# A change to a kernel

A Trainium2 kernel in Tile for eight cores. Each change is traced through the code before it is run; then its result is given, and at the end why.

## The inputs

From the reference program:

~~~python
D_MODEL = 1024
BATCH = 1
SEQ = 512
DEPTH = 2
MLA_HEADS = 8
MLA_NOPE = 64
MLA_ROPE = 32
MLA_V = 64
MLA_Q_RANK = 768
MLA_KV_RANK = 256
DSA_HEADS = 4
DSA_DIM = 64
IDX_HEADS = 8
IDX_DIM = 32
DSA_TOPK_MAX = 256
RET_HEADS = 4
RET_DK = 64
RET_DV = 64
RET_CHUNK = 128
D_FF = 4 * D_MODEL
ROPE_THETA = 10000.0
EPS = 1e-6
Q_BLOCK = 128
MIX_WIDTH = MLA_HEADS * MLA_V + DSA_HEADS * DSA_DIM + RET_HEADS * RET_DV
MLA_COLS = (MLA_Q_RANK, MLA_KV_RANK, MLA_ROPE)
DSA_COLS = (DSA_HEADS * DSA_DIM, DSA_DIM, DSA_DIM, IDX_HEADS * IDX_DIM, IDX_DIM, IDX_HEADS)
RET_COLS = (RET_HEADS * RET_DK, RET_HEADS * RET_DK, RET_HEADS * RET_DV, RET_HEADS * RET_DV)
SPLITS = MLA_COLS + DSA_COLS + RET_COLS
IN_WIDTH = sum(SPLITS)
kernel_name = 'hymba_mla_dsa_retention_block'
_drawn_inputs = setup_float32
def setup_float32(seed: int = 0) -> dict:
    key = jax.random.key(0)
    ks = jax.random.split(key, 16)
    def nrm(k, shape, scale):
        return jax.random.normal(k, shape, jnp.float32) * scale
    def gain(k, shape):
        return 1.0 + 0.05 * jax.random.normal(k, shape, jnp.float32)
    return {
        'x': nrm(ks[0], (BATCH, SEQ, D_MODEL), 1.0),
        'g_mix': gain(ks[1], (DEPTH, D_MODEL)),
        'w_in': nrm(ks[2], (DEPTH, D_MODEL, IN_WIDTH), D_MODEL ** -0.5),
        'g_q': gain(ks[3], (DEPTH, MLA_Q_RANK)),
        'w_uq': nrm(ks[4], (DEPTH, MLA_Q_RANK, MLA_HEADS * (MLA_NOPE + MLA_ROPE)), MLA_Q_RANK ** -0.5),
        'g_kv': gain(ks[5], (DEPTH, MLA_KV_RANK)),
        'w_ukv': nrm(ks[6], (DEPTH, MLA_KV_RANK, MLA_HEADS * (MLA_NOPE + MLA_V)), MLA_KV_RANK ** -0.5),
        'g_ret': gain(ks[7], (DEPTH, RET_HEADS * RET_DV)),
        'w_out': nrm(ks[8], (DEPTH, MIX_WIDTH, D_MODEL), MIX_WIDTH ** -0.5),
        'g_mlp': gain(ks[9], (DEPTH, D_MODEL)),
        'w_ff1': nrm(ks[10], (DEPTH, D_MODEL, D_FF), D_MODEL ** -0.5),
        'w_ff2': nrm(ks[11], (DEPTH, D_FF, D_MODEL), D_FF ** -0.5),
        'g_final': gain(ks[12], (D_MODEL,)),
    }
def setup_float32(seed=0):
    import zlib
    import numpy as np
    out = dict(_drawn_inputs(seed))
    spreads = {}
    factors = {'g_q': 8.0, 'g_kv': 3.972, 'g_ret': 2.814}
    for name, (base, spread) in spreads.items():
        noise = np.random.default_rng([zlib.crc32(name.encode()), seed]).standard_normal(out[name].shape)
        drawn = base * np.exp(spread * noise) if base else spread * noise
        out[name] = __import__('jax').numpy.asarray(drawn.astype(out[name].dtype))
    for name, factor in factors.items():
        out[name] = (out[name] * factor).astype(out[name].dtype)
    return out
def setup_inputs():
    return {k: jnp.asarray(v).astype(jnp.bfloat16) for k, v in setup_float32(0).items()}
~~~

## The kernel

This version passes the check below. Lines that stand in the diff are not repeated here, as marked.

~~~python
import numpy as np
import ml_dtypes
import concourse.bass as bass
from concourse import mybir
F32 = mybir.dt.float32
F16 = mybir.dt.float16
BF = mybir.dt.bfloat16
ALU = mybir.AluOpType
AF = mybir.ActivationFunctionType
AX = mybir.AxisListType
GROUPS = [list(range(8))]
NEG = -1.0e30
PICKED = -3.0e38
EPS = 1e-6
SEQ = 512
OWN = 64
def input_shard_spec():
    ring = ("core_a", "core_b", "hbm")
    return {
        "x": (None, ring, None),
        "w_ff1": (None, None, ring),
        "w_ff2": (None, ring, None),
    }
def _tables():
    pos = np.arange(SEQ, dtype=np.float64)
    def cs(dim):
        inv = 10000.0 ** (-np.arange(0, dim, 2, dtype=np.float32).astype(np.float64) / dim)
        ang = (pos[None, :].astype(np.float32) * inv[:, None].astype(np.float32)).astype(np.float64)
        c, s = np.cos(ang), np.sin(ang)
        return np.concatenate([c, c], 0), np.concatenate([-s, s], 0)
    c32, s32 = cs(32)
    c64, s64 = cs(64)
    z = np.zeros_like(c32)
    rope = np.stack([
        np.concatenate([c32] * 4), np.concatenate([s32] * 4),
        np.concatenate([c64] * 2), np.concatenate([s64] * 2),
        np.concatenate([z, c32] * 2), np.concatenate([z, s32] * 2),
    ], 1)
    rope = rope.reshape(128, 6, 8, OWN).transpose(2, 0, 1, 3).astype(np.float32)
    key = np.arange(SEQ)
    mask = np.zeros((8, 128, SEQ), np.float32)
    decay = np.zeros((8, 128, 4, 4, OWN), np.float32)
    lg = np.log1p(-np.exp2(-5.0 - np.arange(4)))
    for c in range(8):
        q = 64 * c + np.arange(OWN)
        m = np.where(key[None, :] <= q[:, None], 0.0, NEG)
        mask[c] = np.concatenate([m, m], 0)
        rel = q[None, None, :] - key.reshape(4, 128).T[:, :, None]
        d = np.where(rel[:, :, None, :] >= 0,
                     np.exp(np.maximum(rel, 0)[:, :, None, :] * lg[None, None, :, None]), 0.0)
        decay[c] = d / 8.0
    p = np.arange(128)
    swap32 = np.zeros((128, 128), np.float32)
    swap32[p, (p // 32) * 32 + (p % 32 + 16) % 32] = 1
# ... lines 55 to 66 stand in the diff
    nc = tc.nc
    out = outs[0]
# ... lines 69 to 78 stand in the diff
            tc.psum_pool(name="ps", bufs=8) as pp, \
            tc.tile_pool(name="dram", bufs=2, space=bass.MemoryType.DRAM) as dp:
        def ps(shape, dt=F32, name="pb"):
            return pp.tile(shape, dt, name=name, tag="bank")
        x2 = cp.tile([128, 512], F32, name="x2")
        xb = cp.tile([128, 512], BF, name="xb")
        for h in range(2):
            nc.sync.dma_start(out=xb[64 * h:64 * h + 64, :], in_=ins["x"][0, :, 512 * h:512 * h + 512])
# ... lines 87 to 94 stand in the diff
        gr = cp.tile([52, 128], BF, name="gr")
        for nm, a, n in (("g_mix", 0, 16), ("g_mlp", 16, 16), ("g_q", 32, 12), ("g_kv", 44, 4), ("g_ret", 48, 4)):
            nc.gpsimd.dma_start(out=gr[a:a + n, :], in_=ins[nm].rearrange("l (k p) -> (l k) p", p=128))
        rope = cp.tile([128, 6, OWN], F32, name="rope")
        nc.sync.dma_start(out=rope[:], in_=tabs["rope"][bass.ds(pid, 1)].rearrange("c p a b -> (c p) a b"))
        V.tensor_copy(x2[:], xb[:])
        gT = cp.tile([128, 52], F32, name="gT")
# ... lines 102 to 132 stand in the diff
        def rstd_of(src, n, shape, name):
            v = kp.tile(shape, F32, name=name + "v")
            A.activation(v[:], src, AF.Ln, bias=epsc[:], scale=1.0 / n)
            r = kp.tile(shape, F32, name=name + "r")
            A.activation(r[:], v[:], AF.Exp, scale=-0.5)
            return r
        def row_rstd():
            junk = kp.tile([128, 512], F16, name="sqj")
# ... lines 141 to 147 stand in the diff
            hn = kp.tile([128, 512], F16, name="hn")
            V.tensor_scalar(hn[:], x2[:], r[:, 0:1], None, op0=ALU.mult)
            tp = ps([128, 4, 128], F16)
# ... lines 151 to 160 stand in the diff
            s = rope[:, tab + 1, :].unsqueeze(1).to_broadcast([128, nb, OWN])
            xs = kp.tile([128, nb, OWN], F16, name=name + "x", tag="ropex")
            A.copy(xs[:], src)
            y = ps([128, nb, OWN])
            PE.matmul(y[:], lhsT=swap, rhs=xs[:], start=True, stop=True)
            t1 = kp.tile([128, nb, OWN], F32, name=name + "1", tag="rope1")
# ... lines 167 to 178 stand in the diff
                t, base = parts[nm]
                return t[:, k, a - base:b - base]
            hT = norm_T(8 * l, F16, "hT")
            def proj(dst, nm, a, b, pos=None):
                for k in range(8):
                    PE.matmul(dst, lhsT=wcol(nm, k, a, b), rhs=hT[:, k, :], start=(k == 0), stop=(k == 7),
                              tile_position=pos)
            pA = ps([128, 3, OWN])
            for g in range(4):
                proj(pA[32 * g:32 * g + 32, 0, :], "A", 1696, 1728, (0, 32 * g))
            for m in range(2):
                proj(pA[:, 1 + m, :], "A", 1440 + 128 * m, 1568 + 128 * m)
# ... lines 191 to 197 stand in the diff
                    PE.matmul(pw[64 * hh:64 * hh + 64, :], lhsT=hT[:, k, :], rhs=wcol("A", k, 1728, 1736),
                              start=(k == 0), stop=(k == 7), tile_position=(0, 64 * hh))
            wi = kp.tile([128, 4], F32, name="wi")
            for hh in range(2):
                V.tensor_scalar(wi[64 * hh:64 * hh + 64, :],
                                pw[64 * hh:64 * hh + 64, :].rearrange("p (t e) -> p t e", e=2)[:, :, hh],
# ... lines 204 to 210 stand in the diff
            for hh in range(2):
                proj(pB[64 * hh:64 * hh + 64, 2, :], "B", 992, 1056, (0, 64 * hh))
            kvo = ap.tile([128, 3, OWN], F16, name="kvo")
            rope_T(pB[:, 2:3, :], 1, 4, swap32, kvo[:, 2:3, :], "rk")
            sq = kp.tile([128, 2, OWN], BF, name="sqkv")
            A.activation(sq[:], pB[:, 0:2, :], AF.Square)
            pS = ps([128, OWN])
            for m in range(2):
                PE.matmul(pS[:], lhsT=onesb, rhs=sq[:, m, :], start=(m == 0), stop=(m == 1))
            rkv = rstd_of(pS[:], 256.0, [128, OWN], "rkv")
            for m in range(2):
# ... lines 222 to 228 stand in the diff
            for t in range(4):
                pI = ps([128, SEQ])
                for hh in range(2):
                    hd = 2 * t + hh
                    r0 = 32 * (hd % 4)
                    PE.matmul(pI[64 * hh:64 * hh + 64, :], lhsT=idx[r0:r0 + 32, 1 + hd // 4, :], rhs=kif[r0:r0 + 32, :],
                              start=True, stop=True, tile_position=(r0, 64 * hh))
                if t % 2:
# ... lines 237 to 254 stand in the diff
            for m in range(2):
                proj(pC[:, 1 + m, :], "C", 1992 + 128 * m, 2120 + 128 * m)
                proj(pC[:, 3 + m, :], "B", 1056 + 128 * m, 1184 + 128 * m)
                proj(pC[:, 5 + m, :], "C", 1736 + 128 * m, 1864 + 128 * m)
# ... lines 259 to 265 stand in the diff
                PE.matmul(pV[:, 0:64], lhsT=hT[:, k, :], rhs=wcol("B", k, 1376, 1440), start=(k == 0), stop=(k == 7))
            for k in range(8):
                PE.matmul(pV[:, 64:320], lhsT=hT[:, k, :], rhs=wcol("C", k, 2248, 2504), start=(k == 0), stop=(k == 7))
# ... lines 269 to 277 stand in the diff
            sq2 = kp.tile([128, 6, OWN], BF, name="sqq")
            A.activation(sq2[:], pQ[:], AF.Square)
            cqg = kp.tile([128, 6, OWN], F32, name="cqg")
            V.tensor_tensor(cqg[:], pQ[:], gT[:, 32 + 6 * l:38 + 6 * l].unsqueeze(2).to_broadcast([128, 6, OWN]), op=ALU.mult)
            pS2 = ps([128, OWN])
            for m in range(6):
# ... lines 284 to 290 stand in the diff
                hh, t = hd % 2, hd // 2
                for k in range(6):
                    PE.matmul(pN[64 * hh:64 * hh + 64, t, :], lhsT=uq[:, k, 96 * hd:96 * hd + 64], rhs=cqn[:, k, :],
                              start=(k == 0), stop=(k == 5), tile_position=(0, 64 * hh))
                for k in range(6):
                    PE.matmul(pR[64 * hh:64 * hh + 64, t, :], lhsT=uq[:, k, 96 * hd + 32:96 * hd + 96], rhs=cqn[:, k, :],
                              start=(k == 0), stop=(k == 5), tile_position=(0, 64 * hh))
            qn = ap.tile([128, 4, OWN], F16, name="qn")
            A.copy(qn[:], pN[:])
            qr = ap.tile([128, 4, OWN], F16, name="qr")
            rope_T(pR[:], 4, 4, swap32, qr[:], "rr")
            kn = ap.tile([128, 4, SEQ], F16, name="kn")
            vm = ap.tile([128, 4, SEQ], F16, name="vm")
            for t in range(4):
                pK = ps([128, SEQ])
                for hh in range(2):
                    hd = 2 * t + hh
                    for c in range(2):
                        PE.matmul(pK[64 * hh:64 * hh + 64, :], lhsT=ukv[:, c, 128 * hd:128 * hd + 64], rhs=kva[:, c, :],
                                  start=(c == 0), stop=(c == 1), tile_position=(0, 64 * hh))
                A.copy(kn[:, t, :], pK[:])
                pM = ps([128, SEQ])
                for c in range(2):
                    PE.matmul(pM[:], lhsT=kva[:, c, 128 * t:128 * t + 128],
                              rhs=ukv[:, c, :].rearrange("p (h e) -> p h e", e=128)[:, :, 64:128],
# ... lines 316 to 373 stand in the diff
                    hh = hd % 2
                    o = slice(64 * hh, 64 * hh + 64)
                    PE.matmul(pRs[hh][:, j // 2, 2 * (j % 2) + hd // 2, :], lhsT=ka[o, 1 + hd // 2, 128 * j:128 * j + 128],
                              rhs=qk[o, 5 + hd // 2, :], start=True, stop=True, tile_position=(64 * hh, 0))
            pd = kp.tile([128, 4, 2, 2, OWN], F16, name="pd")
            for hh in range(2):
                V.tensor_tensor(
                    pd[:, :, :, hh, :].rearrange("p j m i -> p (j m) i"),
                    pRs[hh][:].rearrange("p a b i -> p (a b) i"),
                    decay[:].rearrange("p j (m e i) -> p (j m) e i", m=2, e=2)[:, :, hh, :], op=ALU.mult)
            pO2 = ps([64, 4, 64])
            for hd in range(4):
                for j in range(4):
                    PE.matmul(pO2[:, hd, :], lhsT=pd[:, j, hd // 2, hd % 2, :], rhs=vt[:, j, 64 + 64 * hd:128 + 64 * hd],
                              start=(j == 0), stop=(j == 3))
            rt = kp.tile([64, 4, 64], F32, name="rt")
            A.copy(rt[:], pO2[:])
            st = kp.tile([64, 4, 6], F32, name="st")
            mv = kp.tile([64, 4, 2], F32, name="mv")
            for hd in range(4):
                V.bn_stats(st[:, hd, :], rt[:, hd, :])
# ... lines 395 to 402 stand in the diff
            G.tensor_tensor(rn2[:], rn[:], rv[:, :, 1:2].to_broadcast([64, 4, 64]), op=ALU.mult)
            pRT = ps([128, 2, OWN], F16)
# ... lines 405 to 438 stand in the diff
            yr = ap.tile([128, 8, 512], BF, name="yr", tag="big8", bufs=2)
            for h in range(2):
                for j in range(4):
                    pY = ps([128, 512])
                    for m in range(4):
                        PE.matmul(pY[:], lhsT=hid[:, m, j].rearrange("p s a -> p (s a)"),
# ... lines 445 to 460 stand in the diff
                              in_=ins["g_final"][512 * h:512 * h + 512].unsqueeze(0).to_broadcast([64, 512]))
        r = row_rstd()
# ... lines 463 to 469 stand in the diff
~~~

## The check

Each version is built for the chip and then run in the instruction-level simulator with its race detector on. The run must end, and the outputs must be finite and agree with the reference within bounds. A version can fail by a data race, a semaphore race, a deadlock, NaN or inf, wrong values, a read of memory that it has not written, or a refusal by the build. The simulator fills memory that was never written with NaN and refuses most reads of bytes that still belong to an earlier tile. Tile gives a tile its slot at its first write; tiles of one tag take their slots in the order in which the code first writes them, while other ready work may be reordered; a deadlock over slots is found when the kernel is built. The race detector takes semaphore waits and drains, with what follows from them, as order. Queue order serves between TensorE's matmuls and transposes, except in the row-tile case below; on another engine it does not order a compute instruction's write after an earlier compute instruction's read, whatever the distance. It also counts as data races, when nothing orders them, two engines on one PSUM bank and 32-partition quadrant, reads included; two matmuls from different row tiles of one tiling mode into one bank and quadrant; and two Pool instructions in which different Q7 cores both read or both write the same 16 partitions, the cores being counted from each operand's start partition. A wait on an engine's compute instruction covers its earlier compute instructions. Most reads of SBUF or PSUM bytes last written under another tensor's name are refused, padding included.

## Change 1, to the kernel above

~~~diff
--- before.py
+++ after.py
@@ -55,12 +55,14 @@
     swap64 = np.zeros((128, 128), np.float32)
     swap64[p, (p // 64) * 64 + (p % 64 + 32) % 64] = 1
     pair = (p[:, None] % 64 == p[None, :] % 64).astype(np.float32)
+    flip = ((p[:, None] + 64) % 128 == p[None, :]).astype(np.float32)
+    low2high = (p[:, None] + 64 == p[None, :]).astype(np.float32)
     return dict(
         rope=rope,
         mask=mask.astype(ml_dtypes.bfloat16),
         decay=decay.reshape(8, 128, 4, 256).astype(np.float16),
         perm=np.stack([swap32, swap64, np.eye(128), pair], 1).astype(np.float16),
-        pair32=pair,
+        pair32=np.stack([pair, flip, low2high], 1),
         identb=np.stack([np.eye(128), np.ones((128, 128))], 1).astype(ml_dtypes.bfloat16),
     )
 def kernel(tc, ins, outs):
@@ -69,10 +71,19 @@
     tabs = {k: nc.inline_tensor(np.ascontiguousarray(v), name="tab_" + k) for k, v in _tables().items()}
     pid = nc.sync.partition_id()
     PE, V, A, G = nc.tensor, nc.vector, nc.scalar, nc.gpsimd
-    def load_w(t, src, n):
+    paced = []
+    SYNC = mybir.DependencyInfo(mybir.DependencyClass.Sync, mybir.DependencyReason.DATA)
+    def paced_dma(out, in_, gate=None):
+        d = nc.sync.dma_start(out=out, in_=in_)
+        if len(paced) >= 4:
+            tc.add_manual_dep(d.ins, paced[-4].ins.name, SYNC)
+        if gate is not None:
+            tc.add_manual_dep(d.ins, gate.ins.name, SYNC)
+        paced.append(d)
+    def load_w(t, src, n, gate=None):
         k = t.shape[1]
         for i in range(0, k, n):
-            nc.sync.dma_start(out=t[:, i:i + n, :], in_=src[:, i:i + n, :])
+            paced_dma(t[:, i:i + n, :], src[:, i:i + n, :], gate)
     A.preload_act_table_set("natural_log_exp_and_others")
     with tc.sbuf_pool(name="const", bufs=1) as cp, tc.sbuf_pool(name="wts", bufs=1) as wp, \
             tc.sbuf_pool(name="act", bufs=1) as ap, tc.sbuf_pool(name="work", bufs=2) as kp, \
@@ -87,8 +98,9 @@
         perm = cp.tile([128, 4, 128], F16, name="perm")
         nc.scalar.dma_start(out=perm[:], in_=tabs["perm"][:])
         swap32, swap64, ident, pairm = (perm[:, i, :] for i in range(4))
-        pair32 = cp.tile([128, 128], F32, name="pair32")
-        nc.scalar.dma_start(out=pair32[:], in_=tabs["pair32"][:])
+        pairs32 = cp.tile([128, 3, 128], F32, name="pair32")
+        nc.scalar.dma_start(out=pairs32[:], in_=tabs["pair32"][:])
+        pair32, flip32, l2h32 = (pairs32[:, i, :] for i in range(3))
         identb2 = cp.tile([128, 2, 128], BF, name="identb")
         nc.scalar.dma_start(out=identb2[:], in_=tabs["identb"][:])
         identb, onesb = identb2[:, 0, :], identb2[:, 1, :]
@@ -102,31 +114,30 @@
         gps = ps([128, 64], BF)
         PE.transpose(gps[:, 0:52], gr[:], identb[0:52, 0:52])
         V.tensor_copy(gT[:], gps[:, 0:52])
-        mhalf = cp.tile([128, 64], F32, name="mhalf")
-        G.memset(mhalf[:], -0.5)
         epsc = cp.tile([128, 1], F32, name="epsc")
         G.memset(epsc[:], EPS)
-        def weights_in(l):
+        def weights_in(l, gate=None):
             w = ins["w_in"][l].rearrange("(k p) f -> p k f", p=128)
             parts = {}
-            for nm, a, b in (("A", 1440, 1736), ("B", 768, 1440), ("D", 0, 768), ("C", 1736, 2760)):
+            for nm, a, b, n in (("A", 1440, 1736, 2), ("B", 768, 1440, 2), ("C", 1736, 2760, 1), ("D", 0, 768, 1)):
                 t = wp.tile([128, 8, b - a], BF, name="w_in" + nm)
-                load_w(t, w[:, :, a:b], 2)
+                load_w(t, w[:, :, a:b], n, gate)
                 parts[nm] = (t, a)
-                if nm == "D":
-                    uq = wp.tile([128, 6, 768], BF, name="w_uq")
-                    load_w(uq, ins["w_uq"][l].rearrange("(k p) f -> p k f", p=128), 2)
-                    ukv = wp.tile([128, 2, 1024], BF, name="w_ukv")
-                    load_w(ukv, ins["w_ukv"][l].rearrange("(k p) f -> p k f", p=128), 1)
+            uq = wp.tile([128, 6, 768], BF, name="w_uq")
+            load_w(uq, ins["w_uq"][l].rearrange("(k p) f -> p k f", p=128), 1, gate)
+            ukv = wp.tile([128, 2, 1024], BF, name="w_ukv")
+            load_w(ukv, ins["w_ukv"][l].rearrange("(k p) f -> p k f", p=128), 1, gate)
+            return parts, uq, ukv
+        def weights_out(l, gate=None):
             wo = wp.tile([128, 8, 1024], BF, name="w_o")
-            load_w(wo, ins["w_out"][l].rearrange("(k p) f -> p k f", p=128), 1)
+            load_w(wo, ins["w_out"][l].rearrange("(k p) f -> p k f", p=128), 1, gate)
             f1 = wp.tile([128, 8, 512], BF, name="w_f1")
-            load_w(f1, ins["w_ff1"][l].rearrange("(k p) f -> p k f", p=128), 2)
+            load_w(f1, ins["w_ff1"][l].rearrange("(k p) f -> p k f", p=128), 2, gate)
             f2 = wp.tile([128, 4, 1024], BF, name="w_f2")
-            load_w(f2, ins["w_ff2"][l].rearrange("(k p) f -> p k f", p=128), 1)
-            return parts, uq, ukv, wo, f1, f2
-        def gather(dst, src, pattern):
-            with tc.collective(replica_groups=GROUPS, shared_outs=[dst], sems=1) as cc:
+            load_w(f2, ins["w_ff2"][l].rearrange("(k p) f -> p k f", p=128), 1, gate)
+            return wo, f1, f2
+        def gather(dst, src, pattern, stream):
+            with tc.collective(replica_groups=GROUPS, shared_outs=[dst], sems=1, stream=stream) as cc:
                 (recv,) = cc.sems
                 inc = cc.remote_dma_broadcast_einops(dst, src, remote_sem=recv, repeat=pattern)
                 cc.wait_inc(recv, inc, acquire=[dst])
@@ -141,7 +152,7 @@
             ss = kp.tile([128, 1], F32, name="ss")
             A.activation(junk[:], x2[:], AF.Square, accum_out=ss[:])
             tot = ps([128, 1])
-            PE.matmul(tot[:], lhsT=pair32[:], rhs=ss[:], start=True, stop=True)
+            PE.matmul(tot[:], lhsT=pair32, rhs=ss[:], start=True, stop=True)
             return rstd_of(tot[:], 1024.0, [128, 1], "rr")
         def norm_T(gcol, dt, name):
             r = row_rstd()
@@ -151,10 +162,10 @@
             for m in range(4):
                 PE.transpose(tp[:, m, :], hn[:, 128 * m:128 * m + 128], ident)
             hT = kp.tile([128, 2, 4, OWN], dt, name=name)
-            V.tensor_tensor(
-                hT[:].rearrange("p h m i -> p m h i"), tp[:].rearrange("p m (h i) -> p m h i", h=2),
-                gT[:, gcol:gcol + 8].rearrange("p (h m) -> p m h", h=2).unsqueeze(3).to_broadcast([128, 4, 2, OWN]),
-                op=ALU.mult)
+            for h in range(2):
+                V.tensor_tensor(
+                    hT[:, h], tp[:, :, 64 * h:64 * h + 64],
+                    gT[:, gcol + 4 * h:gcol + 4 * h + 4].unsqueeze(2).to_broadcast([128, 4, OWN]), op=ALU.mult)
             return hT[:].rearrange("p h m i -> p (h m) i")
         def rope_T(src, nb, tab, swap, dst, name):
             c = rope[:, tab, :].unsqueeze(1).to_broadcast([128, nb, OWN])
@@ -167,12 +178,15 @@
             V.tensor_tensor(t1[:], src, c, op=ALU.mult)
             t2 = kp.tile([128, nb, OWN], F32, name=name + "2", tag="rope2")
             V.tensor_tensor(t2[:], y[:], s, op=ALU.mult)
-            G.tensor_tensor(dst, t1[:], t2[:], op=ALU.add)
+            V.tensor_tensor(dst, t1[:], t2[:], op=ALU.add)
+        def half64(kh):
+            return identb[:, 64 * kh:64 * kh + 64]
         cmask = cp.tile([128, SEQ], BF, name="cmask")
         decay = cp.tile([128, 4, 256], F16, name="decay")
         for l in range(2):
-            parts, uq, ukv, wo, f1, f2 = weights_in(l)
             if l == 0:
+                parts, uq, ukv = weights_in(0)
+                wo, f1, f2 = weights_out(0)
                 nc.sync.dma_start(out=cmask[:], in_=tabs["mask"][bass.ds(pid, 1)].rearrange("c p a -> (c p) a"))
                 nc.sync.dma_start(out=decay[:], in_=tabs["decay"][bass.ds(pid, 1)].rearrange("c p a b -> (c p) a b"))
             def wcol(nm, k, a, b):
@@ -191,7 +205,7 @@
             idx = ap.tile([128, 3, OWN], F16, name="idx")
             rope_T(pA[:], 3, 0, swap32, idx[:], "ri")
             ki = ap.tile([128, 8, OWN], F16, name="ki")
-            gather(ki[:], idx[:, 0, :], "R p i -> S p R i")
+            gather(ki[:], idx[:, 0, :], "R p i -> S p R i", "s0")
             pw = ps([128, 8])
             for hh in range(2):
                 for k in range(8):
@@ -204,7 +218,7 @@
                                 1.0 / 16.0, None, op0=ALU.mult)
             dw = kp.tile([128, 4, 128], F16, name="dw")
             for t in range(4):
-                G.tensor_scalar(dw[:, t, :], pairm, wi[:, t:t + 1], None, op0=ALU.mult)
+                V.tensor_scalar(dw[:, t, :], pairm, wi[:, t:t + 1], None, op0=ALU.mult)
             pB = ps([128, 3, OWN])
             for m in range(2):
                 proj(pB[:, m, :], "B", 768 + 128 * m, 896 + 128 * m)
@@ -222,7 +236,7 @@
                 V.scalar_tensor_tensor(kvo[:, m, :], pB[:, m, :], gT[:, 44 + 2 * l + m:45 + 2 * l + m], rkv[:],
                                        op0=ALU.mult, op1=ALU.mult)
             kva = ap.tile([128, 3, 8, OWN], F16, name="kva")
-            gather(kva[:], kvo[:], "R p c i -> S p c R i")
+            gather(kva[:], kvo[:], "R p c i -> S p c R i", "s1")
             kva = kva[:].rearrange("p c r i -> p c (r i)")
             kif = ki[:].rearrange("p r i -> p (r i)")
             rel = kp.tile([128, 4, SEQ], F16, name="rel", bufs=1)
@@ -237,18 +251,16 @@
                     V.tensor_scalar(rel[:, t, :], pI[:], 0.0, None, op0=ALU.max)
                 else:
                     A.activation(rel[:, t, :], pI[:], AF.Relu)
-            psc = ps([128, SEQ])
+            psc = ps([128, 256])
             for t in range(4):
-                PE.matmul(psc[:], lhsT=dw[:, t, :], rhs=rel[:, t, :], start=(t == 0), stop=False)
-            PE.matmul(psc[:], lhsT=identb, rhs=cmask[:], start=False, stop=True)
-            work = kp.tile([128, SEQ], F32, name="topk", bufs=1)
-            V.tensor_copy(work[:], psc[:])
-            for r in range(16):
-                m8 = kp.tile([128, 8], F32, name="m8")
-                V.max(m8[:], work[:])
-                V.match_replace(work[:], m8[:], work[:], PICKED)
-            sel = kp.tile([128, SEQ], BF, name="sel")
-            V.tensor_scalar(sel[:], work[:], PICKED / 2, NEG, op0=ALU.is_gt, op1=ALU.mult)
+                for hh in range(2):
+                    PE.matmul(psc[64 * hh:64 * hh + 64, :], lhsT=dw[:, t, 0:64], rhs=rel[:, t, 256 * hh:256 * hh + 256],
+                              start=(t == 0), stop=False, tile_position=(0, 64 * hh))
+            for hh in range(2):
+                PE.matmul(psc[64 * hh:64 * hh + 64, :], lhsT=identb[:, 0:64], rhs=cmask[:, 256 * hh:256 * hh + 256],
+                          start=False, stop=True, tile_position=(0, 64 * hh))
+            sc0 = kp.tile([128, 256], F32, name="sc0", bufs=1)
+            V.tensor_copy(sc0[:], psc[:])
             pC = ps([128, 7, OWN])
             for hh in range(2):
                 proj(pC[64 * hh:64 * hh + 64, 0, :], "B", 1312, 1376, (0, 64 * hh))
@@ -259,7 +271,7 @@
             qk = ap.tile([128, 7, OWN], F16, name="qk")
             rope_T(pC[:], 7, 2, swap64, qk[:], "rq")
             ka = ap.tile([128, 3, 8, OWN], F16, name="ka")
-            gather(ka[:], qk[:, 0:3, :], "R p c i -> S p c R i")
+            gather(ka[:], qk[:, 0:3, :], "R p c i -> S p c R i", "s2")
             ka = ka[:].rearrange("p c r i -> p c (r i)")
             pV = ps([64, 320])
             for k in range(8):
@@ -269,9 +281,27 @@
             vo = ap.tile([64, 320], F16, name="vo")
             A.copy(vo[:], pV[:])
             vd = dp.tile([SEQ, 320], F16, name="vd")
-            gather(vd[:], vo[:], "R i f -> S (R i) f")
+            gather(vd[:], vo[:], "R i f -> S (R i) f", "s3")
             vt = ap.tile([128, 4, 320], F16, name="vt")
-            nc.gpsimd.dma_start(out=vt[:], in_=vd[:].rearrange("(j p) f -> p j f", p=128))
+            vdma = nc.gpsimd.dma_start(out=vt[:], in_=vd[:].rearrange("(j p) f -> p j f", p=128))
+            if l == 0:
+                nparts = weights_in(1, vdma)
+            else:
+                wo, f1, f2 = weights_out(1, vdma)
+            pG = ps([128, 2, OWN])
+            for m in range(2):
+                proj(pG[:, m, :], "C", 2504 + 128 * m, 2632 + 128 * m)
+            rg = kp.tile([128, 2, OWN], F32, name="rg")
+            A.copy(rg[:], pG[:])
+            th = kp.tile([128, 2, OWN], F32, name="th")
+            G.tensor_scalar(th[:], rg[:], -40.0, None, op0=ALU.max)
+            A.activation(th[:], th[:], AF.Exp, scale=-1.0)
+            A.activation(th[:], th[:], AF.Ln, bias=1.0)
+            A.activation(th[:], th[:], AF.Exp, scale=-1.0)
+            gate = kp.tile([128, 2, OWN], F32, name="gate")
+            for m in range(2):
+                G.tensor_scalar(gate[:, m, :], th[:, m, :], gT[:, 48 + 2 * l + m:49 + 2 * l + m], None, op0=ALU.mult)
+            G.tensor_tensor(gate[:], gate[:], rg[:], op=ALU.mult)
             pQ = ps([128, 6, OWN])
             for m in range(6):
                 proj(pQ[:, m, :], "D", 128 * m, 128 * m + 128)
@@ -284,7 +314,7 @@
                 PE.matmul(pS2[:], lhsT=onesb, rhs=sq2[:, m, :], start=(m == 0), stop=(m == 5))
             rq = rstd_of(pS2[:], 768.0, [128, OWN], "rcq")
             cqn = kp.tile([128, 6, OWN], F16, name="cqn")
-            G.tensor_tensor(cqn[:], cqg[:], rq[:].unsqueeze(1).to_broadcast([128, 6, OWN]), op=ALU.mult)
+            V.tensor_tensor(cqn[:], cqg[:], rq[:].unsqueeze(1).to_broadcast([128, 6, OWN]), op=ALU.mult)
             pN = ps([128, 4, OWN])
             pR = ps([128, 4, OWN])
             for hd in range(8):
@@ -316,58 +346,55 @@
                               start=(c == 0), stop=(c == 1))
                 A.copy(vm[:, t, :], pM[:])
             mixT = ap.tile([128, 8, OWN], F16, name="mixT")
-            def softmax_T(pT, scale):
-                mx = kp.tile([128, 1], F32, name="mx")
+            def soft_exp(pT, scale):
+                mx = kp.tile([128, 1], F32, name="mx", bufs=4)
                 V.reduce_max(mx[:], pT, axis=AX.X)
-                nb = kp.tile([128, 1], F32, name="nb")
+                nb = kp.tile([128, 1], F32, name="nb", bufs=4)
                 V.tensor_scalar(nb[:], mx[:], -scale, None, op0=ALU.mult)
-                e = kp.tile([128, SEQ], F16, name="e")
-                sm = kp.tile([128, 1], F32, name="sm")
+                e = kp.tile([128, SEQ], F16, name="e", bufs=3)
+                sm = kp.tile([128, 1], F32, name="sm", bufs=4)
                 A.activation(e[:], pT, AF.Exp, bias=nb[:], scale=scale, accum_out=sm[:])
-                ri = kp.tile([128, 1], F32, name="ri")
+                ri = kp.tile([128, 1], F32, name="ri", bufs=4)
                 V.reciprocal(ri[:], sm[:])
-                dg = kp.tile([128, 128], F16, name="dg")
-                G.tensor_scalar(dg[:], ident, ri[:], None, op0=ALU.mult)
+                dg = kp.tile([128, 128], F16, name="dg", bufs=3)
+                V.tensor_scalar(dg[:], ident, ri[:], None, op0=ALU.mult)
+                return e, dg
+            def soft_T(e, dg, eng):
                 pP = ps([128, 4, 128])
                 for j in range(4):
                     PE.matmul(pP[:, j, :], lhsT=e[:, 128 * j:128 * j + 128], rhs=dg[:], start=True, stop=True)
-                pt = kp.tile([128, 4, 128], F16, name="pt")
-                A.copy(pt[:], pP[:])
+                pt = kp.tile([128, 4, 128], F16, name="pt", bufs=3)
+                eng(pt[:], pP[:])
                 return pt
-            def half_scores(pT, pairs, bias):
+            def half_scores(pT, pairs, stop):
                 for hh in range(2):
                     o = slice(64 * hh, 64 * hh + 64)
                     for n, (q, kk) in enumerate(pairs):
                         PE.matmul(pT[o, :], lhsT=q[o, :], rhs=kk[o, :], start=(n == 0), stop=False,
                                   tile_position=(64 * hh, 64 * hh))
-                    for n, b in enumerate(bias):
-                        PE.matmul(pT[o, :], lhsT=identb[o, 64 * hh:64 * hh + 64], rhs=b[o, :], start=False,
-                                  stop=(n == len(bias) - 1), tile_position=(64 * hh, 64 * hh))
+                    PE.matmul(pT[o, :], lhsT=identb[o, 64 * hh:64 * hh + 64], rhs=cmask[o, :], start=False,
+                              stop=stop, tile_position=(64 * hh, 64 * hh))
             pO = ps([128, 4, OWN])
+            pTs = []
             for t in range(4):
                 pT = ps([128, SEQ])
-                half_scores(pT, [(qn[:, t, :], kn[:, t, :]), (qr[:, t, :], kva[:, 2, :])], [cmask[:]])
-                pt = softmax_T(pT[:], 96.0 ** -0.5)
+                half_scores(pT, [(qn[:, t, :], kn[:, t, :]), (qr[:, t, :], kva[:, 2, :])], True)
+                pTs.append(pT)
+            def mla_tail(t, e, dg):
+                pt = soft_T(e, dg, A.copy)
                 for hh in range(2):
                     for j in range(4):
                         PE.matmul(pO[64 * hh:64 * hh + 64, t, :], lhsT=vm[:, j, 128 * t + 64 * hh:128 * t + 64 * hh + 64],
                                   rhs=pt[:, j, 64 * hh:64 * hh + 64], start=(j == 0), stop=(j == 3),
                                   tile_position=(0, 64 * hh))
+            prev = None
+            for t in range(4):
+                cur = soft_exp(pTs[t][:], 96.0 ** -0.5)
+                if prev is not None:
+                    mla_tail(t - 1, *prev)
+                prev = cur
+            mla_tail(3, *prev)
             A.copy(mixT[:, 0:4, :], pO[:])
-            pG = ps([128, 2, OWN])
-            for m in range(2):
-                proj(pG[:, m, :], "C", 2504 + 128 * m, 2632 + 128 * m)
-            rg = kp.tile([128, 2, OWN], F32, name="rg")
-            A.copy(rg[:], pG[:])
-            th = kp.tile([128, 2, OWN], F32, name="th")
-            G.tensor_scalar(th[:], rg[:], -40.0, None, op0=ALU.max)
-            A.activation(th[:], th[:], AF.Exp, scale=-1.0)
-            A.activation(th[:], th[:], AF.Ln, bias=1.0)
-            A.activation(th[:], th[:], AF.Exp, scale=-1.0)
-            gate = kp.tile([128, 2, OWN], F32, name="gate")
-            for m in range(2):
-                G.tensor_scalar(gate[:, m, :], th[:, m, :], gT[:, 48 + 2 * l + m:49 + 2 * l + m], None, op0=ALU.mult)
-            G.tensor_tensor(gate[:], gate[:], rg[:], op=ALU.mult)
             pRs = [ps([128, 2, 4, OWN]) for _ in range(2)]
             for j in range(4):
                 for hd in range(4):
@@ -395,8 +422,9 @@
             for hd in range(4):
                 V.bn_aggr(mv[:, hd, :], st[:, hd, :])
             rv = kp.tile([64, 4, 2], F32, name="rv")
-            G.tensor_scalar(rv[:], mv[:], EPS, None, op0=ALU.add)
-            G.tensor_tensor(rv[:, :, 1], rv[:, :, 1], mhalf[0:64, 0:4], op=ALU.pow)
+            A.activation(rv[:], mv[:], AF.Relu)
+            A.activation(rv[:], rv[:], AF.Ln, bias=epsc[0:64, :])
+            A.activation(rv[:], rv[:], AF.Exp, scale=-0.5)
             rn = kp.tile([64, 4, 64], F32, name="rn")
             G.tensor_tensor(rn[:], rt[:], mv[:, :, 0:1].to_broadcast([64, 4, 64]), op=ALU.subtract)
             rn2 = kp.tile([64, 4, 64], F16, name="rn2")
@@ -405,34 +433,86 @@
             for m in range(2):
                 PE.transpose(pRT[:, m, :], rn2[:, 2 * m:2 * m + 2, :].rearrange("p a b -> p (a b)"), ident[0:64, 0:64])
             V.tensor_tensor(mixT[:, 6:8, :], pRT[:], gate[:], op=ALU.mult)
-            pO3 = ps([128, 2, OWN])
+            pDs = []
             for t in range(2):
                 pT = ps([128, SEQ])
-                half_scores(pT, [(qk[:, 3 + t, :], ka[:, 0, :])], [cmask[:], sel[:]])
-                pt = softmax_T(pT[:], 0.125)
+                half_scores(pT, [(qk[:, 3 + t, :], ka[:, 0, :])], False)
+                pDs.append(pT)
+            pX = ps([128, 512])
+            for n, k in enumerate((0, 1, 2, 3, 6, 7)):
+                for h in range(2):
+                    PE.matmul(pX[64 * h:64 * h + 64, :], lhsT=mixT[:, k, :], rhs=wo[:, k, 512 * h:512 * h + 512],
+                              start=(n == 0), stop=False, tile_position=(0, 64 * h))
+            work = kp.tile([128, 256], F32, name="topk", bufs=1)
+            srt = kp.tile([128, 128], F32, name="srt", bufs=1)
+            for r in range(16):
+                m8 = srt[:, 8 * r:8 * r + 8]
+                src = sc0 if r == 0 else work
+                V.max(m8, src[:])
+                if r < 15:
+                    V.match_replace(work[:], m8, src[:], PICKED)
+            pF = ps([128, 128])
+            PE.matmul(pF[:], lhsT=flip32, rhs=srt[:], start=True, stop=True)
+            hi = kp.tile([128, 128], F32, name="hi")
+            V.tensor_tensor(hi[:], srt[:], pF[:, ::-1], op=ALU.max)
+            thr = kp.tile([128, 1], F32, name="thr")
+            V.tensor_reduce(thr[:], hi[:], axis=AX.X, op=ALU.min)
+            cnt = kp.tile([128, 2], F32, name="cnt")
+            gtm = kp.tile([128, 256], BF, name="gtm")
+            V.tensor_scalar(gtm[:], sc0[:], thr[:], 0.0, op0=ALU.is_gt, op1=ALU.add, accum_out=cnt[:, 0:1])
+            eqm = kp.tile([128, 256], BF, name="eqm")
+            V.tensor_scalar(eqm[:], sc0[:], thr[:], 0.0, op0=ALU.is_equal, op1=ALU.add, accum_out=cnt[:, 1:2])
+            below = kp.tile([128, 256], BF, name="below")
+            V.tensor_scalar(below[:], sc0[:], thr[:], NEG, op0=ALU.is_lt, op1=ALU.mult)
+            pC2 = ps([128, 1])
+            PE.matmul(pC2[:], lhsT=pair32, rhs=cnt[:, 0:1], start=True, stop=False)
+            PE.matmul(pC2[:], lhsT=l2h32, rhs=cnt[:, 1:2], start=False, stop=True)
+            before = kp.tile([128, 1], F32, name="before")
+            V.tensor_copy(before[:], pC2[:])
+            cum = kp.tile([128, 256], F32, name="cum")
+            V.tensor_tensor_scan(cum[:], eqm[:], eqm[:], before[:], ALU.add, ALU.max)
+            late = kp.tile([128, 256], BF, name="late")
+            V.scalar_tensor_tensor(late[:], cum[:], 128.5, eqm[:], op0=ALU.is_gt, op1=ALU.mult)
+            V.tensor_scalar(late[:], late[:], NEG, None, op0=ALU.mult)
+            pO3 = ps([128, 2, OWN])
+            es = []
+            for t in range(2):
+                for hh in range(2):
+                    for kh in range(2):
+                        o = slice(64 * kh, 64 * kh + 64)
+                        for n, b in enumerate((below, late)):
+                            PE.matmul(pDs[t][64 * hh:64 * hh + 64, 256 * kh:256 * kh + 256],
+                                      lhsT=half64(kh), rhs=b[:], start=False, stop=(n == 1),
+                                      tile_position=(0, 64 * hh))
+                es.append(soft_exp(pDs[t][:], 0.125))
+            for t in range(2):
+                pt = soft_T(*es[t], A.copy if t else V.tensor_copy)
                 for hh in range(2):
                     for j in range(4):
                         PE.matmul(pO3[64 * hh:64 * hh + 64, t, :], lhsT=vt[:, j, 0:64],
                                   rhs=pt[:, j, 64 * hh:64 * hh + 64], start=(j == 0), stop=(j == 3),
                                   tile_position=(0, 64 * hh))
             A.copy(mixT[:, 4:6, :], pO3[:])
-            pX = ps([128, 512])
-            for n, k in enumerate((0, 1, 2, 3, 6, 7, 4, 5)):
+            for n, k in enumerate((4, 5)):
                 for h in range(2):
                     PE.matmul(pX[64 * h:64 * h + 64, :], lhsT=mixT[:, k, :], rhs=wo[:, k, 512 * h:512 * h + 512],
-                              start=(n == 0), stop=(n == 7), tile_position=(0, 64 * h))
+                              start=False, stop=(n == 1), tile_position=(0, 64 * h))
             V.tensor_tensor(x2[:], pX[:], x2[:], op=ALU.add)
             h2 = norm_T(16 + 8 * l, F16, "h2T")
             h2a = ap.tile([128, 8, 8, OWN], F16, name="h2a", tag="big8", bufs=2)
-            gather(h2a[:], h2, "R p k i -> S p k R i")
-            h2a = h2a[:].rearrange("p k r i -> p k (r i)")
+            for h in range(2):
+                gather(h2a[:, 4 * h:4 * h + 4], h2[:, 4 * h:4 * h + 4], "R p k i -> S p k R i", "s%d" % h)
+            h2f = h2a[:].rearrange("p k r i -> p k (r i)")
             hid = ap.tile([128, 4, 4, 8, 16], BF, name="hid")
+            pFs = [ps([128, SEQ]) for _ in range(4)]
+            for h in range(2):
+                for m in range(4):
+                    for k in range(4 * h, 4 * h + 4):
+                        PE.matmul(pFs[m][:], lhsT=f1[:, k, 128 * m:128 * m + 128], rhs=h2f[:, k, :],
+                                  start=(k == 0), stop=(k == 7))
             for m in range(4):
-                pF = ps([128, SEQ])
-                for k in range(8):
-                    PE.matmul(pF[:], lhsT=f1[:, k, 128 * m:128 * m + 128], rhs=h2a[:, k, :], start=(k == 0), stop=(k == 7))
                 rl = kp.tile([128, SEQ], F32, name="rl")
-                A.activation(rl[:], pF[:], AF.Relu)
+                A.activation(rl[:], pFs[m][:], AF.Relu)
                 r4 = rl[:].rearrange("p (s j a) -> p j s a", s=8, j=4)
                 V.tensor_tensor(hid[:, m], r4, r4, op=ALU.mult)
             yp = ap.tile([128, 4, 1024], BF, name="yp", tag="big8", bufs=2)
@@ -445,16 +525,21 @@
                                   rhs=f2[:, m, 512 * h:512 * h + 512], start=(m == 0), stop=(m == 3))
                     (A.copy if j % 2 else V.tensor_copy)(yp[:, j, 512 * h:512 * h + 512], pY[:])
                 o = slice(64 * h, 64 * h + 64)
-                with tc.collective(replica_groups=GROUPS, shared_outs=[yr[o]], sems=1) as cc:
+                with tc.collective(replica_groups=GROUPS, shared_outs=[yr[o]], sems=1, stream="s%d" % (2 + h)) as cc:
                     (recv,) = cc.sems
                     inc = cc.remote_dma_broadcast_einops(
                         yr[o], yp[:, :, 512 * h:512 * h + 512], remote_sem=recv,
                         rearrange="R (S a) j f -> S (j a) R f", sizes={"a": 16})
                     cc.wait_inc(recv, inc, acquire=[yr[o]])
             pZ = ps([128, 512])
-            for r in range(8):
-                PE.matmul(pZ[:], lhsT=identb, rhs=yr[:, r, :], start=(r == 0), stop=(r == 7))
-            V.tensor_tensor(x2[:], pZ[:], x2[:], op=ALU.add)
+            for h in range(2):
+                o = slice(64 * h, 64 * h + 64)
+                for r in range(8):
+                    PE.matmul(pZ[o, :], lhsT=identb[o, 64 * h:64 * h + 64], rhs=yr[o, r, :], start=(r == 0), stop=(r == 7),
+                              tile_position=(64 * h, 64 * h))
+                V.tensor_tensor(x2[o, :], pZ[o, :], x2[o, :], op=ALU.add)
+            if l == 0:
+                parts, uq, ukv = nparts
         gf = cp.tile([128, 512], BF, name="gf")
         for h in range(2):
             nc.sync.dma_start(out=gf[64 * h:64 * h + 64, :],
@@ -463,7 +548,7 @@
         y = kp.tile([128, 512], BF, name="y")
         V.scalar_tensor_tensor(y[:], x2[:], r[:, 0:1], gf[:], op0=ALU.mult, op1=ALU.mult)
         ya = ap.tile([128, 8, 512], BF, name="ya", tag="big8", bufs=2)
-        gather(ya[:], y[:], "R p f -> S p R f")
+        gather(ya[:], y[:], "R p f -> S p R f", "s0")
         ov = out[0].rearrange("(r i) (h f) -> h i r f", r=8, h=2)
         for h in range(2):
             (nc.sync if h else nc.scalar).dma_start(out=ov[h], in_=ya[64 * h:64 * h + 64])
~~~

### Trace

1. The diff, hunk by hunk.
   - Tables: `pair32` becomes a [128,3,128] stack of `pair`, `flip` and `low2high`.
   - `paced_dma`, and a `gate` argument on `load_w`.
   - `pairs32` tile with three views.
   - `mhalf` removed; `weights_in` split into `weights_in` and `weights_out`; order C before D.
   - `gather` takes a stream.
   - `row_rstd` uses the new view; `norm_T` does two multiplies.
   - `rope_T`, `dw` and `cqn` move from Pool to VectorE; `half64` added.
   - Index scores become `psc` [128,256], copied to `sc0`.
   - Layer 1's `weights_in` loads are requested inside layer 0; the `pG` block moves earlier.
   - Softmax split into `soft_exp` and `soft_T`; four `pT` banks open together.
   - `rv` by Relu, Ln, Exp instead of pow.
   - Top-k on two halves, with `srt`, `pF`, `thr`, `cnt`, `pC2`, `cum`, `late`; `pX` opened early.
   - `h2a` gathered in halves; `pFs` holds four banks; `pZ` summed in halves.

2. Tables. `flip[p,q]` is 1 where (p+64)%128 = q, so `pF[q]` holds `srt[(q+64)%128]`. `low2high` has p+64 = q, so only outputs 64 to 127 receive anything. The tile is [128,3,128] F32 under one DMA, matching the stack on axis 1. `pair32` is now an AP, and `lhsT=pair32` drops the `[:]`. `mhalf` was read only by the removed pow line. Names agree.

3. Paced DMAs. Does a cycle arise? The k-th DMA depends on the (k-4)-th, always earlier on SP. Layer 0 issues 4+4+8+8+6+2 = 32 from `weights_in`, then 8+4+4 = 16 from `weights_out`. The first layer 1 DMA waits on the 45th, an `f2` load of layer 0, which waits on nothing from layer 1. The gate `vdma` is a Pool DMA that reads `vd`, and no weight that it gates feeds it. The edges only point backwards.

4. Layer 1 weight tiles with `bufs=1` are written in code before layer 0 has finished reading. `w_inC` of layer 0 is read by `pG` after `weights_in(1, vdma)`; `w_inD`, `uq` and `ukv` are read later still. Does the second first-write overwrite, or deadlock? The slot comes at the first write, and a release depends on all accessors of the old tile, so the DMA waits for the `pG`, `pQ`, `pN` and `pM` matmuls. Those need `hT`, the gathers and old weights, none behind a layer 1 DMA. They are other ready work and may pass the blocked DMA. No printed SP DMA of layer 0 after that point is needed by them: `cmask` and `decay` were issued before. Python names: `wcol` reads `parts`, and `parts, uq, ukv = nparts` comes at the loop end, so layer 0 keeps its handles. `wo, f1, f2` for layer 1 are bound before `pX`, their old readers all in layer 0. Closed by the release rule.

5. `norm_T`. For h, `hT[:, h]` is [128,4,64], `tp[:, :, 64h:64h+64]` is [128,4,64], gains columns gcol+4h to gcol+4h+3. The old `(h m)` split gives the same columns. One PSUM input each; legal.

6. Engine moves. `rope_T`'s add has two SBUF inputs starting at partition 0; so has `cqn`. `dw` takes a pointer scalar from `wi`. All VectorE-legal.

7. `psc`. Group hh writes partitions 64hh to 64hh+63 with keys 256hh to 256hh+255. `dw[:, t, 0:64]` has p%64 = q, so both heads of t are summed. t=0 starts each pair of quadrants separately, t=1..3 and the mask accumulate. The Trainium skill's PSUM page says the clear covers only the written quadrants of the bank, so hh=1's start leaves hh=0 alone. Row 64hh+q of `sc0` is query q over half hh.

8. Top-k. Round 0 reads `sc0` and writes `work`; rounds 1 to 14 read and write `work`; round 15 reads only. All 128 columns of `srt` are written before `pF`. With both lists sorted descending, max(A[i], B[127-i]) over i is the top 128 of the union, and its minimum is the 128th value. 16 rounds of 8 before also gave 128. `pF[:, ::-1]` is a step of -1 in PSUM: one PSUM input, element aligned; whether the slicing accepts the negative step rests on NumPy-like indexing.

9. Ties. `cnt[:,0]` counts above, `cnt[:,1]` equal; both columns are written before `pC2`. `before` is the total above, plus low-half equals on the high partitions. The scan gives max(eq+state, eq) = state+eq since state is not negative. An equal key at running rank 129 exceeds 128.5 and gets NEG; rank 128 stays. Core 0, query 0: one valid key, threshold about -1e30, the valid key is above it and untouched; masked keys keep the causal mask. No infinity: sums reach some -3e30 at most. Would an inexact flip matter? The factors are 0 and 1; at worst one borderline key would change.

10. `pDs`. `half_scores` starts on full 512 columns per half of the partitions from row tiles 0 and 64, into different quadrants. Later matmuls add with `lhsT=half64(kh)`: output i takes `b[64kh+i]`, columns 256kh on, for both hh. This matches step 7. They use full rows, another tiling mode from the 64-row ones. Bits stay set between, since no other start targets these banks while the tiles live. `pX` likewise: start at n=0, stays open, k=4,5 add after `A.copy(mixT[:, 4:6, :], ...)`. The k=0..3, 6, 7 reads follow their writers.

11. Bank slots. MLA: four `pT`, then `pP` for t=0, then `pO` at its first write, 6 live. DSA: two `pDs`, `pX`, `pF`, `pC2`, `pP`, `pO3`: at most 7, and a second `pP` makes 8 only if nothing has been freed; `pF` is freed once `hi` is made. `pO3` first writes after the first `pP`, needing only `pt`. MLP: `pFs` 4, then `pY`. No tile waits on a later one beyond 8.

12. Work tags. `e`, `dg`, `pt` have 3 slots; the MLA loop holds prev and cur, DSA holds two in `es`. `mx`, `nb`, `sm`, `ri` have 4. `gate` lives from early until `mixT[:, 6:8]`, one per layer with 2 slots. Growth is a few KiB while weights take about 88 KiB of 208; no tight total.

13. `rv`. Relu keeps variance; a negative mean becomes 0, then Ln with bias `epsc[0:64, :]` is finite, Exp at -0.5 gives the reciprocal root. `rn` still subtracts `mv`, unchanged. Finite.

14. `h2a` halves: disjoint `4h:4h+4` on streams s0 and s1; FF1 k=0..3 reads the first, k=4..7 the second, each bank m accumulating k=0..7 with one start. How streams keep semaphores apart is inside the builder and is left out. Tag `big8`: `h2a`, `yp`, then `yr` after FF1 releases `h2a`; no later read of `h2a` exists, so two slots suffice.

15. `pZ`. h uses row tile 64h into partitions 64h on: different quadrants for the two row tiles. VectorE reads h=0 while PE may write h=1, other quadrants of the bank, which the Trainium skill's PSUM page states run clean; Tile orders them as one tensor besides. `yr[o]` is its own collective's output.

16. Weighing. The riskiest access is the layer 1 weight DMA over tiles layer 0 still reads; the release depending on all accessors closes it. The reversed PSUM slice and stream handling remain as small builder uncertainties. No fault was found; the forecast is a pass.

Verdict before the run: it passes the check (chance of passing: 77 in 100).

### Result

The version was refused by the build.

~~~text
ValueError: Not enough space for pool "work" with 66.75 kb per partition, max_allocated=0 in MemoryType.SB. There was 65.96875 kb per partition left
Pool allocated at kernel.py:103
~~~

## Trying a fix

The message gives pool "work" a need of 66.75 kb per partition, with 65.96875 kb left: short by 0.78125 kb, or 800 bytes. The change raised both sides. In `work`, the third slots of `e` and `pt` add 1 KiB each, `cum` adds 2 KiB, `gtm`, `eqm`, `below` and `late` 1 KiB each, `hi` 1 KiB; removing `sel` returns only 2 KiB. In `const`, `pairs32` adds 1 KiB and `mhalf` returns 0.25. A repair must free 800 bytes. `cum` is [128, 256] F32, 1 KiB a slot, and takes the pool's default of two slots although each layer writes it once and reads it once, directly afterwards. One slot, as for `sc0` and `srt`, suffices; every softmax buffer keeps its depth. This is one shared total, so no other place needs mending.

~~~diff
--- before.py
+++ after.py
@@ -470,5 +470,5 @@
             before = kp.tile([128, 1], F32, name="before")
             V.tensor_copy(before[:], pC2[:])
-            cum = kp.tile([128, 256], F32, name="cum")
+            cum = kp.tile([128, 256], F32, name="cum", bufs=1)
             V.tensor_tensor_scan(cum[:], eqm[:], eqm[:], before[:], ALU.add, ALU.max)
             late = kp.tile([128, 256], BF, name="late")
~~~

The pool falls from 66.75 to 65.75 kb, which leaves 0.21875 kb. Layer 1 writes `cum` only after layer 0's first `late` instruction has read it, and that read waits on nothing from layer 1, so one slot cannot deadlock. The refusal came before any run, so it may hide another fault: the reversed `pF` slice, the collective streams or the mixed row tilings of `pDs` are untested. That remains the main doubt. Chance of passing: 77 in 100.

The patched version stopped with an error in the simulator.

~~~text
concourse.bass_interp.WorkerFailure: Worker process crashed during simulation: 2 (exit code 1), 4 (exit code 1), 6 (exit code 1), 7 (exit code 1), 8 (exit code 1)
Worker 2 raised RuntimeError: I-1070: start=False matmul into pb_988 outside an open accumulation group in that PSUM bank (none started, already stopped, or the data belongs to another group): missing start=True?
(The other workers' errors are in this exception's `raised`, and on stderr.)
~~~

### A second try, on top of the first

The build now passes, so the first fault is gone, and one that it hid shows: a `start=False` matmul outside an open group in its bank. `pb_988` names no printed variable; tracing the flags leaves `pDs`. `half_scores(..., False)` opens one group over all 512 columns of each 64-partition half. For each `hh`, the new loop adds `below` and `late` first for `kh` 0, into columns 0 to 255, and `stop=(n == 1)` closes the half's group there. The `kh` 1 pair, into columns 256 to 511, then adds to a stopped group. In printed code `psc`, `pC2`, `pX`, `pFs` and `pZ` stop only with their last matmul in each half. The repair must stop after both key halves; a new start for `kh` 1 would instead discard the scores.

~~~diff
--- before.py
+++ after.py
@@ -483,5 +483,5 @@
                         for n, b in enumerate((below, late)):
                             PE.matmul(pDs[t][64 * hh:64 * hh + 64, 256 * kh:256 * kh + 256],
-                                      lhsT=half64(kh), rhs=b[:], start=False, stop=(n == 1),
+                                      lhsT=half64(kh), rhs=b[:], start=False, stop=(kh == 1 and n == 1),
                                       tile_position=(0, 64 * hh))
                 es.append(soft_exp(pDs[t][:], 0.125))
~~~

Each half of a `pDs` bank now has one start, in `half_scores`, and one stop, on its eighth and last matmul, so no `start=False` matmul follows a stop. The sums and the buffers are unchanged. The remaining risk is that the stopping matmul names only columns 256 to 511, or that the tracker objects to the change from 64-row tiles to full rows within a group. Later code, unreached so far, may hold a further fault. Chance of passing: 72 in 100.

The patched version passed the check.

The run confirms the patched version in the simulator; it was not run on a chip. The first patch cures the space shortage and gives up a second slot of `cum`. The last moves only the stop; the Trainium skill's PSUM page gives that flag no observable effect, so it quiets the check while the sums stay the same. "Eighth and last matmul" is false: it is the sixth, two from `half_scores` and four added.

## Why change 1 failed

The space rule comes from the build: each pool must fit in what the earlier pools leave. Before the change 8288 bytes were spare; it adds 8320 to "work" and 768 to const, 9088 in all.

The group rule comes from the simulator: in this kernel a matmul with `start=False` needs a group still open in its bank on the partitions it writes. Before, `stop=(n == len(bias) - 1)` fell on each half's last full-width matmul.

On a chip. The build refuses this version, so no program exists and nothing reaches a chip.

The trace in hindsight. Step 12 went wrong: "Growth is a few KiB while weights take about 88 KiB of 208; no tight total." The weight figure is right, 90240 bytes, but it was set against the whole partition. Const, act and "work" were never added, although `tile(...)` lines for them stand in print. Nor was the growth summed. The same step checked that three and four buffers were enough for liveness, but not what they cost.

Step 10 followed the starts and the has_written bits of `pDs`, but not the stops. Listing each matmul's two flags in issue order would have shown a stop after the first key half and two additions behind it. The refusal by the build hid this second fault until the space was found.

The patched version passed with the reversed `pF` slice of step 8 and the streams of step 14 in it.

To carry over. When a change adds tile names or buffers, or enlarges a tile, in any SBUF pool, sum all the SBUF pools in bytes per partition before calling the growth small: for each tag its largest tile, padded, times its buffers. A large weight pool is a reason to do the sum. When a loop is added around the matmuls of an open group, check that the stop falls only on its last pass.
